# A change to a kernel

A Trainium2 kernel in Tile for eight cores. Each change is traced through the code before it is run; then its result is given, and at the end why.

## The inputs

From the reference program:

~~~python
D_MODEL = 1024
BATCH = 1
SEQ = 1024
DEPTH = 2
POOL_WINDOWS = (2, 4, 8, 16)
POOL_GROUP = D_MODEL // 8
POOL_WIDTH = POOL_GROUP * len(POOL_WINDOWS)
SSM_D_INNER = D_MODEL
SSM_HEAD_DIM = 64
SSM_HEADS = SSM_D_INNER // SSM_HEAD_DIM
SSM_GROUPS = 2
SSM_STATE = 128
SSM_CONV = 4
SSM_CHUNK = 128
SSM_CONV_DIM = SSM_D_INNER + 2 * SSM_GROUPS * SSM_STATE
EVEN_IN = POOL_WIDTH + SSM_D_INNER + SSM_CONV_DIM + SSM_HEADS
EVEN_MIX = POOL_WIDTH + SSM_D_INNER
FOX_HEADS = 8
FOX_HEAD_DIM = 64
FOX_WIDTH = FOX_HEADS * FOX_HEAD_DIM
MLA_HEADS = 8
MLA_NOPE = 64
MLA_ROPE = 32
MLA_V = 64
MLA_Q_RANK = 512
MLA_KV_RANK = 256
ROPE_THETA = 10000.0
ODD_IN = 3 * FOX_WIDTH + FOX_HEADS + MLA_Q_RANK + MLA_KV_RANK + MLA_ROPE
ODD_MIX = FOX_WIDTH + MLA_HEADS * MLA_V
ATTN_BLOCK = 128
D_FF = -(-8 * D_MODEL // (3 * 256)) * 256
DEEPNORM_ALPHA = (2 * DEPTH) ** 0.25
DEEPNORM_BETA = (8 * DEPTH) ** -0.25
N_EVEN = (DEPTH + 1) // 2
N_ODD = DEPTH // 2
LN_EPS = 1e-5
RMS_EPS = 1e-6
~~~

## The kernel

This version passes the check below. Parts that the changes do not touch are left out, as marked.

~~~python
from contextlib import ExitStack
import numpy as np
import ml_dtypes
import concourse.bass as bass
from concourse import mybir
BF = mybir.dt.bfloat16
H = mybir.dt.float16
F32 = mybir.dt.float32
ACT = mybir.ActivationFunctionType
OP = mybir.AluOpType
AX = mybir.AxisListType
ALPHA = float((2 * 2) ** 0.25)
G8 = [list(range(8))]
LN_EPS = 1e-5
RMS_EPS = 1e-6
BIG = -1.0e30
INFLIGHT = 3
NLOC = 6
def input_shard_spec():
    return {}
def _consts():
    b16 = ml_dtypes.bfloat16
# ... lines 23 to 25 left out
    tri = (i[:, None] <= i[None, :]).astype(np.float32)
# ... lines 27 to 34 left out
    band = np.zeros((2, 144, 4, 128), np.float32)
# ... lines 36 to 51 left out
def kernel(tc, ins, outs):
# ... lines 53 to 55 left out
    dr = {k: nc.inline_tensor(v, name="cst_" + k) for k, v in cst.items()}
    pid = nc.sync.partition_id()
    V, S, P, PE = nc.vector, nc.scalar, nc.gpsimd, nc.tensor
# ... lines 59 to 65 left out
    ):
        xbig = cm.tile([128, 8192], H, name="xbig")
        hr = [cm.tile([128, 8, 128], H, name="hr%d" % j) for j in range(2)]
        yo = cm.tile([128, 8, 128], H, name="yo")
        rdt = cm.tile([128, 8, 4], F32, name="rdt")
        rlf = cm.tile([128, 8, 1], F32, name="rlf")
# ... lines 72 to 79 left out
        free_sems = list(cc.sems)
        def exchange(*parts, mode="rearrange"):
            done = []
            for d, s_, pat in parts:
                sem = free_sems.pop(0)
                done.append((sem, cc.remote_dma_broadcast_einops(d, s_, remote_sem=sem, **{mode: pat}), d))
            trig = cc.triggers[-1]
            for sem, n, d in done:
                cc.wait_inc(sem, n, acquire=[d])
            return trig
        sb_even = tc.sbuf_pool(name="even", bufs=1)
        sb = sb_even.__enter__()
        def bank(shape=(128, 512), dt=F32, p=ppa):
            return p.tile(list(shape), dt, name="bank", tag="bank")
        def bankb(shape=(128, 512), dt=F32):
            return bank(shape, dt, ppb)
        wdma = []
        gate = [None]
        def wdep(inst):
            if len(wdma) >= INFLIGHT:
                tc.add_manual_dep(inst.ins, wdma[-INFLIGHT].ins.name,
                                  mybir.DependencyInfo(mybir.DependencyClass.Sync, mybir.DependencyReason.DATA),
                                  reason="bounded weight stream")
            if gate[0] is not None:
                tc.add_manual_dep(inst.ins, gate[0].ins.name,
                                  mybir.DependencyInfo(mybir.DependencyClass.Sync, mybir.DependencyReason.DATA),
                                  reason="weight stream held behind an exchange")
                gate[0] = None
            wdma.append(inst)
        def load_w(src, rows, c0, c1, r0=0, eng=None):
            n = c1 - c0 if isinstance(c0, int) else 256
            cols = slice(c0, c1) if isinstance(c0, int) else bass.ds(c0, n)
            t = wp.tile([128, rows, n], BF, name="w", tag="w")
            wdep((eng or nc.sync).dma_start(out=t[:], in_=src[r0 * 128:(r0 + rows) * 128, cols].rearrange("(k p) n -> p k n", p=128)))
            return t
        S.preload_act_table_set("natural_log_exp_and_others")
        W = ins["even_w_in"][0]
        w_c = load_w(W, 8, 2816, 3088, eng=nc.scalar)
        pk_ = cp.tile([128, 4, 128], BF, name="pk_")
        nc.scalar.dma_start(out=pk_[:], in_=dr["pk"][:, :].rearrange("p (a b) -> p a b", a=4))
        ident, trib, maskA, maskB = (pk_[:, j, :] for j in range(4))
        vec = cp.tile([32, 128], BF, name="vec")
        vcw = cp.tile([16, 128], BF, name="vcw")
        V.memset(vec[:], 0.0)
        V.memset(vcw[:], 0.0)
        mhalf = cp.tile([128, 1], F32, name="mhalf")
        V.memset(mhalf[:], -0.5)
        ones_b = cp.tile([128, 1], BF, name="ones_b")
        V.memset(ones_b[:], 1.0)
        ones_f = cp.tile([128, 128], F32, name="ones_f")
        V.memset(ones_f[:], 1.0)
        identh = cp.tile([128, 128], H, name="identh")
        V.tensor_copy(out=identh[:], in_=ident)
        tri = cp.tile([128, 128], F32, name="tri")
        V.tensor_copy(out=tri[:], in_=trib)
        xo = sb.tile([128, 1024], BF, name="xo")
        xh = sb.tile([16, 1024], BF, name="xh")
        x = ins["x"]
        nc.sync.dma_start(out=xo[:], in_=x[0, bass.ds(pid * 128, 128), :])
        w_b = load_w(W, 8, 2560, 2816)
        w_x = [load_w(W, 8, 1536, 1792)]
        cw, cb = ins["conv_w"][0], ins["conv_b"]
        grp = nc.s_assert_within(pid >> 2, 0, 1)
        offs = [pid * 128, grp * 128 + 1024, grp * 128 + 1280]
        for j in range(3):
# ... lines 145 to 147 left out
        dsk = cp.tile([128, 1], BF, name="dsk")
# ... lines 149 to 152 left out
        dtb = cp.tile([128, 16], BF, name="dtb")
        P.dma_start(out=dtb[:], in_=ins["dt_bias"][0:1, :].broadcast_to([128, 16]))
        alg = cp.tile([128, 16], BF, name="alg")
        P.dma_start(out=alg[:], in_=ins["a_log"][0:1, :].broadcast_to([128, 16]))
        sel = cp.tile([32, 16, 128], BF, name="sel")
        P.dma_start(out=sel[:], in_=dr["sel"][:, :].rearrange("p (a b) -> p a b", a=16))
        R_NW, R_PS, R_QN, R_KN = 0, 8, 12, 16
        def vrow(r, n, src):
            P.dma_start(out=vec[r:r + n, :], in_=src)
# ... lines 162 to 165 left out
        fgb = cp.tile([128, 8], BF, name="fgb")
        P.dma_start(out=fgb[:], in_=ins["fgate_b"][0:1, :].broadcast_to([128, 8]))
        w_fl = cp.tile([128, 8, 8], BF, name="w_fl")
        P.dma_start(out=w_fl[:], in_=ins["odd_w_in"][0][:, 1536:1544].rearrange("(k p) n -> p k n", p=128))
        def warm(n):
            wb = bank()
            for _ in range(n):
                PE.matmul(wb[:], ident, pk_[:], start=True, stop=True)
        xT = cm.tile([128, 8, 128], BF, name="xT0", tag="xT", bufs=2)
        xhT = cm.tile([128, 8, 16], BF, name="xhT")
        pb = bank([128, 8, 128], BF)
        for k in range(8):
            PE.transpose(pb[:, k, :], xo[:, k * 128:(k + 1) * 128], ident)
        V.tensor_copy(out=xT[:, 0:4, :], in_=pb[:, 0:4, :])
        S.copy(out=xT[:, 4:8, :], in_=pb[:, 4:8, :])
        sxbc = [sb.tile([128, 8, 128], H, name="sxbc%d" % j) for j in range(3)]
        pdt = bankb([128, 16])
        for k in range(8):
            PE.matmul(pdt[:], xT[:, k, :], w_c[:, k, 256:272], start=(k == 0), stop=(k == 7))
        sdt = sb.tile([128, 8, 4], F32, name="sdt")
        zt = sb.tile([128, 16], F32, name="zt")
        V.tensor_add(zt[:], pdt[:], dtb[:])
        za = sb.tile([128, 16], F32, name="za")
        V.scalar_tensor_tensor(out=za[:], in0=zt[:], scalar=-1.0, in1=zt[:], op0=OP.mult, op1=OP.max)
        S.activation(za[:], za[:], ACT.Exp, scale=-1.0)
        S.activation(za[:], za[:], ACT.Ln, bias=1.0)
        ea = sb.tile([128, 16], F32, name="ea")
        S.activation(ea[:], alg[:], ACT.Exp)
        V.scalar_tensor_tensor(out=sdt[:, :, 0:2], in0=zt[:].rearrange("p (s e) -> p s e", e=2), scalar=0.0,
                               in1=za[:].rearrange("p (s e) -> p s e", e=2), op0=OP.max, op1=OP.add)
        V.scalar_tensor_tensor(out=sdt[:, :, 2:4], in0=sdt[:, :, 0:2], scalar=-1.0,
                               in1=ea[:].rearrange("p (s e) -> p s e", e=2), op0=OP.mult, op1=OP.mult)
# ... lines 198 to 202 left out
        for m in (2, 3, 0, 1):
            typ, g = 1 + m // 2, m % 2
            eng = V.tensor_copy if g == 0 else S.copy
            eng(out=sxbc[typ][:, 4 * g:4 * g + 4, :], in_=pbc[:, m:m + 1, :].broadcast_to([128, 4, 128]))
        exchange(*[(cin[j], sxbc[j][:], "R p S t -> S p R t") for j in (1, 2)])
        pv_ = bankb([128, 16], BF)
        PE.transpose(pv_[:], vcw[:], pk_[0:16, 0, 0:16])
        colc = cp.tile([128, 16], F32, name="colc")
        V.tensor_copy(out=colc[:], in_=pv_[:])
        diag = cp.tile([128, 12, 128], BF, name="diag")
# ... lines 213 to 215 left out
        def in_x(m):
            for k in range(8):
                PE.matmul(pxs[m // 4][:, m % 4, :], w_x[m // 2][:, k, (m % 2) * 128:(m % 2) * 128 + 128], xT[:, k, :], start=(k == 0), stop=(k == 7))
        def evac_x(j):
            V.tensor_copy(out=sxbc[0][:, 4 * j:4 * j + 2, :], in_=pxs[j][:, 0:2, :])
            S.copy(out=sxbc[0][:, 4 * j + 2:4 * j + 4, :], in_=pxs[j][:, 2:4, :])
# ... lines 222 to 228 left out
        ah2 = sb.tile([128, 2, 16], BF, name="ah2")
        V.tensor_copy(out=ah2[:, 0, :], in_=pac[:])
# ... lines 231 to 233 left out
        ahl = sb.tile([32, 128], BF, name="ahl")
        V.tensor_copy(out=ahl[:], in_=pat[:])
        nahl = sb.tile([32, 128], BF, name="nahl")
        V.tensor_scalar(nahl[:], pat[:], -1.0, None, OP.mult)
        in_x(6)
        in_x(7)
        evac_x(1)
        gate[0] = exchange((cin[0], sxbc[0][:], "R p S t -> S p R t"))
        dtc = sb.tile([128, 16], F32, name="dtc")
        V.tensor_copy(out=dtc[:].rearrange("p (c h) -> p c h", h=2), in_=rdt[:, :, 0:2])
        dskf = cp.tile([128, 1], F32, name="dskf")
        V.tensor_copy(out=dskf[:], in_=dsk[:])
        E = sb.tile([128, 8, 2, 128], BF, name="E")
        ELf = sb.tile([128, 8, 2], F32, name="ELf")
        L = sb.tile([128, 8, 2, 128], BF, name="L")
# ... lines 249 to 260 left out
        dd = sb.tile([128, 16], F32, name="dd")
        V.tensor_tensor(dd[:].unsqueeze(2), dtc[:].unsqueeze(2), L[:].rearrange("p c h t -> p (c h) t")[:, :, 127:128], OP.mult)
        w_z += [load_w(W, 8, 512 + 256 * j, 768 + 256 * j) for j in range(1, 4)]
        nc.sync.dma_start(out=xh[:], in_=x[0, bass.ds(((pid + 7) % 8) * 128 + 112, 16), :])
        w_u = [load_w(W, 4, 0, 512, 4 * j) for j in range(2)]
        band = cp.tile([128, 4, 128], BF, name="band")
        bandh = cp.tile([16, 4, 128], BF, name="bandh")
        fst = nc.s_assert_within((pid + 7) >> 3, 0, 1)
        nc.sync.dma_start(out=band[:], in_=dr["band"][bass.ds(fst, 1), 0:128, :].rearrange("o p (g t) -> (o p) g t", g=4))
        nc.sync.dma_start(out=bandh[:], in_=dr["band"][bass.ds(fst, 1), 128:144, :].rearrange("o p (g t) -> (o p) g t", g=4))
        poolw = cp.tile([128, 4, 128], BF, name="poolw")
        nc.sync.dma_start(out=poolw[:], in_=ins["pool_w"][0].rearrange("g c d -> c g d"))
        wo = [load_w(ins["even_w_out"][0], 2, 0, 1024, 2 * j) for j in range(6)]
        rope = cp.tile([128, 32], F32, name="rope")
        nc.sync.dma_start(out=rope[:], in_=dr["rope"][bass.ds(pid * 128, 128), :])
        cv = [sb.tile([128, 1024], H, name="cv%d" % j) for j in range(3)]
# ... lines 277 to 288 left out
        Bt = sb.tile([128, 8, 128], BF, name="Bt", tag="sxbc1")
        xdt = sb.tile([128, 8, 2, 64], BF, name="xdt")
        xdd = sb.tile([128, 8, 2, 64], BF, name="xdd", tag="sxbc2")
        xsT = sb.tile([128, 8, 128], BF, name="xsT")
        cbm = sb.tile([128, 8, 128], BF, name="cbm")
        M = sb.tile([128, 8, 2, 128], BF, name="M")
        Ce = sb.tile([128, 8, 2, 128], BF, name="Ce")
# ... lines 296 to 298 left out
        V.tensor_copy(out=Bt[:], in_=pt[:])
# ... lines 300 to 304 left out
        S.copy(out=xsT[:], in_=pt2[:])
# ... lines 306 to 310 left out
        for q in range(2):
# ... lines 312 to 315 left out
            S.copy(out=cbm[:, 4 * q:4 * q + 4, :], in_=pcb[:])
        def z_group(j):
            pz = bankb([128, 4, 128])
            for m in range(4):
                for k in range(8):
                    PE.matmul(pz[:, m, :], w_z[2 * j + m // 2][:, k, (m % 2) * 128:(m % 2) * 128 + 128], xT[:, k, :], start=(k == 0), stop=(k == 7))
            return pz
        def silu_z(j, pz):
            S.activation(sz[:, 4 * j:4 * j + 4, :], pz[:], ACT.Silu)
        def mmul(q):
            s_ = slice(4 * q, 4 * q + 4)
            V.tensor_tensor(M[:, s_, :, :], L[:, s_, :, :], cbm[:, s_, :].unsqueeze(2).broadcast_to([128, 4, 2, 128]), OP.mult)
        sz = sb.tile([128, 8, 128], H, name="sz")
        szw = sb.tile([128, 8, 128], H, name="szw")
        hst = [sb.tile([128, 2, 64], F32, name="hst%d" % c, tag="hst", bufs=2) for c in range(8)]
        hb = [sb.tile([128, 2, 64], BF, name="hb%d" % c) for c in range(8)]
        psts = []
        def states(q):
            pst = bank([128, 4, 2, 64])
            for i in range(4 - q):
                c = 4 * q + i
                PE.matmul(pst[:, i, :, :], Bt[:, c, :], xdd[:, c, :, :], start=True, stop=True)
            psts.append(pst)
        def step(c):
            if c == 0:
                V.tensor_copy(out=hst[1][:], in_=psts[0][:, 0, :, :])
            else:
                for h in range(2):
                    V.scalar_tensor_tensor(out=hst[c + 1][:, h, :], in0=hst[c][:, h, :], scalar=ELf[:, c, h:h + 1],
                                           in1=psts[c // 4][:, c % 4, h, :], op0=OP.mult, op1=OP.add)
            S.copy(out=hb[c + 1][:], in_=hst[c + 1][:])
        ysrc = sb.tile([128, 8, 128], H, name="ysrc", tag="sxbc0")
        def y_out(q):
            py = bank([128, 4, 128])
            for i in range(4):
                c = 4 * q + i
                for h in range(2):
                    o = py[64 * h:64 * h + 64, i, :]
                    if c > 0:
                        PE.matmul(o, hb[c][:, h, :], Ce[:, c, h, :], start=True, stop=False)
                    PE.matmul(o, xdt[:, c, h, :], M[:, c, h, :], start=(c == 0), stop=True)
            V.scalar_tensor_tensor(out=ysrc[:, 4 * q:4 * q + 4, :].rearrange("p a t -> p (a t)"),
                                   in0=xs[:, 512 * q:512 * q + 512], scalar=dskf[:, 0:1],
                                   in1=py[:].rearrange("p a t -> p (a t)"), op0=OP.mult, op1=OP.add)
        pz0 = z_group(0)
        states(0)
# ... lines 362 to 364 left out
        for c in (1, 2, 3):
            step(c)
        silu_z(0, pz0)
        mmul(1)
        for c in (4, 5, 6):
            step(c)
        pz1 = z_group(1)
        silu_z(1, pz1)
        pu = bankb()
        for k in range(8):
            PE.matmul(pu[:], xT[:, k, :], w_u[k // 4][:, k % 4, :], start=(k == 0), stop=(k == 7))
        ut = sb.tile([128, 512], H, name="ut")
        S.copy(out=ut[:], in_=pu[:])
        y_out(0)
        y_out(1)
        yr = yo
        exchange((yr[:], ysrc[:], "R p S t -> S p R t"))
        pvb = bankb([128, 32], BF)
        PE.transpose(pvb[:], vec[:], pk_[0:32, 0, 0:32])
        col = cp.tile([128, 32], F32, name="col")
        V.tensor_copy(out=col[:], in_=pvb[:])
        P.tensor_tensor(szw[:], sz[:], col[:, R_NW:R_NW + 8].unsqueeze(2).broadcast_to([128, 8, 128]), OP.mult)
        pb2 = bankb([128, 8, 16], BF)
        for k in range(8):
            PE.transpose(pb2[:, k, :], xh[:, k * 128:(k + 1) * 128], pk_[0:16, 0, 0:16])
        V.tensor_copy(out=xhT[:], in_=pb2[:])
        puh = bankb([16, 512])
        for k in range(8):
            PE.matmul(puh[:], xhT[:, k, :], w_u[k // 4][:, k % 4, :], start=(k == 0), stop=(k == 7))
        uh = sb.tile([16, 512], H, name="uh")
        S.copy(out=uh[:], in_=puh[:])
        pd = bankb([128, 4, 128])
        for g in range(4):
            PE.matmul(pd[:, g, :], ut[:, g * 128:(g + 1) * 128], band[:, g, :], start=True, stop=False)
            PE.matmul(pd[:, g, :], uh[:, g * 128:(g + 1) * 128], bandh[:, g, :], start=False, stop=True)
        dT = sb.tile([128, 4, 128], H, name="dT")
        S.copy(out=dT[:], in_=pd[:])
        pyp = bankb([128, 4, 128])
        for g in range(4):
            PE.matmul(pyp[:, g, :], poolw[:, g, :], dT[:, g, :], start=True, stop=True)
        ypT = sb.tile([128, 4, 128], H, name="ypT")
        V.tensor_tensor(ypT[:], pyp[:], col[:, R_PS:R_PS + 4].unsqueeze(2).broadcast_to([128, 4, 128]), OP.mult)
        base = cm.tile([128, 1024], F32, name="base", tag="xr", bufs=2)
        for hf in range(2):
            pm = bankb()
            for g in range(4):
                PE.matmul(pm[:], ypT[:, g, :], wo[g // 2][:, g % 2, hf * 512:hf * 512 + 512], start=(g == 0), stop=(g == 3))
            V.scalar_tensor_tensor(out=base[:, hf * 512:hf * 512 + 512], in0=xo[:, hf * 512:hf * 512 + 512],
                                   scalar=ALPHA, in1=pm[:], op0=OP.mult, op1=OP.add)
        def rstd_of(dst, src, eps, scale=1.0):
            V.tensor_scalar(dst, src, scale, eps, OP.mult, OP.add)
            P.tensor_tensor(dst, dst, mhalf[:], OP.pow)
        def load_gb(g_row, b_row):
            rows = []
            for nm_, src_row in (("gb", g_row), ("bb", b_row)):
                t = cm.tile([128, 1024], H, name=nm_, tag="bcr", bufs=2)
                P.dma_start(out=t[:], in_=src_row.broadcast_to([128, 1024]))
                rows.append(t)
            return rows
        def ln_stats(st):
            mv = cm.tile([128, 2], F32, name="mv", bufs=2)
            V.bn_aggr(out=mv[:], in_=st[:].rearrange("p a b -> p (a b)"))
            rs = cm.tile([128, 1], F32, name="rs", bufs=2)
            rstd_of(rs[:], mv[:, 1:2], LN_EPS)
            return mv, rs
        def layer_norm(r, st, gb, bb):
            pbs = [bank([128, 4, 128], F32) for _ in range(2)]
            for c in range(8):
                PE.matmul(pbs[c // 4][:, c % 4, :], bb[:, c * 128:c * 128 + 128], identh[:], start=(c % 4 == 0), stop=False)
            warm(8)
            mv, rs = ln_stats(st)
            rg = cm.tile([128, 1024], H, name="rg")
            for hf in range(2):
                s_ = slice(hf * 512, hf * 512 + 512)
                V.tensor_tensor(rg[:, s_], r[:, s_], gb[:, s_], OP.mult)
            dg = cm.tile([128, 2, 128], H, name="dg")
            V.tensor_scalar(dg[:, 0, :], identh[:], rs[:, 0:1], None, OP.mult)
            nb = cm.tile([128, 1], F32, name="nb", bufs=2)
            V.scalar_tensor_tensor(out=nb[:], in0=mv[:, 0:1], scalar=-1.0, in1=rs[:], op0=OP.mult, op1=OP.mult)
            V.tensor_scalar(dg[:, 1, :], identh[:], nb[:, 0:1], None, OP.mult)
            xT = cm.tile([128, 8, 128], H, name="xT", tag="xT", bufs=2)
            for c in range(8):
                PE.matmul(pbs[c // 4][:, c % 4, :], rg[:, c * 128:c * 128 + 128], dg[:, 0, :], start=False, stop=False)
                PE.matmul(pbs[c // 4][:, c % 4, :], gb[:, c * 128:c * 128 + 128], dg[:, 1, :], start=False, stop=(c % 4 == 3))
            V.tensor_copy(out=xT[:, 0:4, :], in_=pbs[0][:])
            S.copy(out=xT[:, 4:8, :], in_=pbs[1][:])
            def residual():
                n = cm.tile([128, 1024], H, name="n")
                S.activation(n[:], r[:], ACT.Identity, scale=rs[:, 0:1], bias=nb[:, 0:1])
                xr = cm.tile([128, 1024], F32, name="xr", tag="xr", bufs=2)
                P.tensor_tensor(xr[:], n[:], gb[:], OP.mult)
                P.tensor_tensor(xr[:], xr[:], bb[:], OP.add)
                return xr
            return xT, residual
        def final_norm(r, st, gb, bb):
            mv, rs = ln_stats(st)
            nb = cm.tile([128, 1], F32, name="nb", bufs=2)
            V.scalar_tensor_tensor(out=nb[:], in0=mv[:, 0:1], scalar=-1.0, in1=rs[:], op0=OP.mult, op1=OP.mult)
            y = cm.tile([128, 1024], BF, name="y", tag="xr", bufs=2)
            n = cm.tile([128, 1024], H, name="n")
            S.activation(n[:, 512:], r[:, 512:], ACT.Identity, scale=rs[:, 0:1], bias=nb[:, 0:1])
            V.tensor_scalar(n[:, 0:512], r[:, 0:512], rs[:, 0:1], nb[:, 0:1], OP.mult, OP.add)
            for hf in range(2):
                s_ = slice(512 * hf, 512 * hf + 512)
                V.tensor_tensor(n[:, s_], n[:, s_], gb[:, s_], OP.mult)
                V.tensor_tensor(y[:, s_], n[:, s_], bb[:, s_], OP.add)
            return y
        def ffn(l, xT, residual):
            wgt, wup, wdn = ins["ffn_w_gate"][l], ins["ffn_w_up"][l], ins["ffn_w_down"][l]
            fp = tc.sbuf_pool(name="ffn%d" % l, bufs=1, reuse_waits="tile")
            fb = fp.__enter__()
            hs = [fb.tile([128, 8, 128], H, name="hs%d" % j) for j in range(2)]
            wl = [(load_w(wgt, 8, 256 * j, 256 * j + 256), load_w(wup, 8, 256 * j, 256 * j + 256)) for j in range(NLOC // 2)]
            off = pid * 256 + NLOC * 128
            wtp = (load_w(wgt, 8, off, None), load_w(wup, 8, off, None))
            wds = {f: load_w(wdn, 2, 0, 1024, f) for f in range(0, 8, 2)}
            gate[0] = exchange(*[(xa[j], xT[:, 4 * j:4 * j + 4, :], "R p k t -> S p R k t") for j in range(2)], mode="repeat")
            wds.update({f: load_w(wdn, 2, 0, 1024, f) for f in range(8, 22, 2)})
            xr = residual()
            nxt = load_gb(ins["ln_ffn_g"][l:l + 1, :], ins["ln_ffn_b"][l:l + 1, :])
            hT = cm.tile([128, NLOC, 128], H, name="hT")
            for j in range(NLOC // 2):
                wg, wu = wl[j]
                pg = bankb([128, 4, 128])
                for m in range(4):
                    w = wg if m < 2 else wu
                    for k in range(8):
                        PE.matmul(pg[:, m, :], w[:, k, (m % 2) * 128:(m % 2) * 128 + 128], xT[:, k, :], start=(k == 0), stop=(k == 7))
                sg = cm.tile([128, 512], H, name="sgt", bufs=2)
                sgv = sg[:, 0:256].rearrange("p (a t) -> p a t", a=2)
                S.activation(sgv, pg[:, 0:2, :], ACT.Silu)
                V.tensor_tensor(hT[:, 2 * j:2 * j + 2, :], sgv, pg[:, 2:4, :], OP.mult)
            pd = [bank(), bank()]
            def down(n_, f, lt, hf):
                PE.matmul(pd[hf][:], lt, wds[f - f % 2][:, f % 2, hf * 512:hf * 512 + 512], start=(n_ == 0), stop=(n_ == 21))
            for f in range(NLOC):
                for hf in range(2):
                    down(f, f, hT[:, f, :], hf)
            for m in range(2):
                for hf in range(2):
                    pg = [bank([128, 4, 128]), bankb([128, 4, 128])]
                    for k in range(8):
                        for i in range(2):
                            PE.matmul(pg[i][:], wtp[i][:, k, m * 128:m * 128 + 128], xa[k // 4][:, 4 * hf:4 * hf + 4, k % 4, :],
                                      start=(k == 0), stop=(k == 7))
                    sg = cm.tile([128, 512], H, name="sgt", bufs=2)
                    sgv = sg[:].rearrange("p (a t) -> p a t", a=4)
                    S.activation(sgv, pg[0][:], ACT.Silu)
                    V.tensor_tensor(hs[m][:, 4 * hf:4 * hf + 4, :], sgv, pg[1][:], OP.mult)
                exchange((hr[m][:], hs[m][:], "R p S t -> S p R t"))
            for R_ in range(8):
                for hf in range(2):
                    down(NLOC + R_, NLOC + 2 * R_, hr[0][:, R_, :], hf)
            for hf in range(2):
                for R_ in range(8):
                    down(NLOC + 8 + R_, NLOC + 2 * R_ + 1, hr[1][:, R_, :], hf)
            out_ = resid(pd, xr)
            fp.__exit__(None, None, None)
            return out_ + (nxt,)
        def resid(pd, xr, scale=None):
            r = cm.tile([128, 1024], H, name="r")
            st = cm.tile([128, 2, 6], F32, name="st", bufs=2)
            for hf in range(2):
                s_ = slice(hf * 512, hf * 512 + 512)
                if scale is None:
                    V.scalar_tensor_tensor(out=r[:, s_], in0=xr[:, s_], scalar=ALPHA, in1=pd[hf][:], op0=OP.mult, op1=OP.add)
                else:
                    V.scalar_tensor_tensor(out=r[:, s_], in0=pd[hf][:], scalar=scale, in1=xr[:, s_], op0=OP.mult, op1=OP.add)
                V.bn_stats(out=st[:, hf, :], in_=r[:, s_])
            return r, st
        gb0 = load_gb(ins["ln_mix_g"][0:1, :], ins["ln_mix_b"][0:1, :])
        y2 = sb.tile([128, 8, 128], H, name="y2")
        y1 = sb.tile([128, 8, 128], BF, name="y1")
        V.tensor_tensor(y2[:], yr[:], szw[:], OP.mult)
        V.tensor_tensor(y1[:], yr[:], sz[:], OP.mult)
        S.activation(y1[:], y1[:], ACT.Square)
        pd = [bank(), bank()]
        pss = bank([128, 1])
        for hf in range(2):
# ... lines 544 to 548 left out
        rsn = sb.tile([128, 1], F32, name="rsn")
        rstd_of(rsn[:], pss[:], RMS_EPS, 1.0 / 1024)
        r, st = resid(pd, base, rsn[:, 0:1])
        xT1, xr1 = layer_norm(r, st, *gb0)
        sb_even.__exit__(None, None, None)
        r, st, gb1 = ffn(0, xT1, xr1)
        xT2, res2 = layer_norm(r, st, *gb1)
        sb_odd = tc.sbuf_pool(name="odd", bufs=1, reuse_waits="tile")
        sb = sb_odd.__enter__()
        WO = ins["odd_w_in"][0]
# ... lines 559 to 565 left out
        sfx = sb.tile([128, 8, 196], BF, name="sfx")
        sml = sb.tile([128, 8, 258], H, name="sml")
# ... lines 568 to 570 left out
        DT = (BF, H)
        qTs = [sb.tile([128, 1024], DT[h], name="qT%d" % h) for h in range(2)]
        kTs = [sb.tile([128, 1024], DT[h], name="kT%d" % h) for h in range(2)]
# ... lines 574 to 586 left out
        slf = sb.tile([128, 8, 1], F32, name="slf")
        fz = sb.tile([128, 8], F32, name="fz")
        V.tensor_add(fz[:], pkv[:, 288:296], fgb[:])
        fa = sb.tile([128, 8], F32, name="fa")
        V.scalar_tensor_tensor(out=fa[:], in0=fz[:], scalar=-1.0, in1=fz[:], op0=OP.mult, op1=OP.max)
        S.activation(fa[:], fa[:], ACT.Exp, scale=-1.0)
        S.activation(fa[:], fa[:], ACT.Ln, bias=1.0)
        V.scalar_tensor_tensor(out=slf[:, :, 0], in0=fz[:], scalar=0.0, in1=fa[:], op0=OP.min, op1=OP.subtract)
        exchange((rlf[:], slf[:], "R p S e -> S p R e"))
        krf = sb.tile([128, 32], F32, name="krf")
        V.tensor_copy(out=krf[:], in_=pkv[:, 256:288])
        junk = sb.tile([128, 512], BF, name="junk")
        ssq = sb.tile([128, 2], F32, name="ssq")
        S.activation(junk[:, 0:256], pkv[:, 0:256], ACT.Square, scale=float(256 ** -0.5), accum_out=ssq[:, 1:2])
        S.activation(junk[:], pcq[:], ACT.Square, scale=float(512 ** -0.5), accum_out=ssq[:, 0:1])
        rsq = sb.tile([128, 2], F32, name="rsq")
        V.tensor_scalar(rsq[:], ssq[:], RMS_EPS, None, OP.add)
        P.tensor_tensor(rsq[:], rsq[:], mhalf[:].broadcast_to([128, 2]), OP.pow)
        kt_ = sb.tile([128, 64], F32, name="kt_")
        kro = sb.tile([128, 1, 32], BF, name="kro")
# ... lines 607 to 612 left out
        P.tensor_copy(out=sml[:, :, 160:192], in_=kro[:].broadcast_to([128, 8, 32]))
        cqn = sb.tile([128, 768], H, name="cqn")
        V.tensor_scalar(cqn[:, 0:512], pcq[:], rsq[:, 0:1], float(96 ** -0.5), OP.mult, OP.mult)
        V.tensor_scalar(cqn[:, 512:768], pkv[:, 0:256], rsq[:, 1:2], None, OP.mult)
        cqT = sb.tile([128, 6, 128], H, name="cqT")
        for j, w in enumerate((w_q, w_k, w_v)):
# ... lines 619 to 623 left out
            elif j == 1:
# ... lines 625 to 628 left out
                V.tensor_tensor(cqT[:], ptc[:], col[:, R_QN:R_QN + 6].unsqueeze(2).broadcast_to([128, 6, 128]), OP.mult)
            else:
                S.copy(out=sfx[:, :, 130:194], in_=pq[:])
        exchange((rfx, sfx[:], "R p S e -> S p R e"))
        qrf = sb.tile([128, 8, 32], F32, name="qrf")
# ... lines 634 to 647 left out
        rt = sb.tile([128, 8, 64], F32, name="rt")
# ... lines 649 to 652 left out
        V.tensor_tensor(sml[:, :, 64:80], rt[:, :, 0:16], rt[:, :, 16:32], OP.subtract)
        P.tensor_tensor(sml[:, :, 80:96], rt[:, :, 32:48], rt[:, :, 48:64], OP.add)
        gate[0] = exchange((rml, sml[:], "R p S e -> S p R e"))
        xr2 = res2()
        gb2 = load_gb(ins["ln_mix_g"][1:2, :], ins["ln_mix_b"][1:2, :])
        wout = []
        OW = ins["odd_w_out"][0]
        for j in range(4):
            t = wp.tile([128, 2, 1024], BF, name="w", tag="w")
            for hh in range(2):
                wdep(nc.sync.dma_start(out=t[64 * hh:64 * hh + 64, :, :],
                                       in_=OW[512 * hh + 128 * j:512 * hh + 128 * j + 128, :].rearrange("(r p) n -> p r n", p=64)))
            wout.append(t)
        lfx = sb.tile([128, 8], F32, name="lfx")
        V.memset(lfx[:, 0:1], 0.0)
        for c in range(1, 8):
            V.tensor_add(lfx[:, c:c + 1], lfx[:, c - 1:c], rlf[:, c - 1, :])
        pf = bank([128, 8])
        PE.matmul(pf[:], tri[:], rlf[:].rearrange("p r e -> p (r e)"), start=True, stop=False)
        PE.matmul(pf[:], ones_f[:], lfx[:], start=False, stop=True)
        fhl = sb.tile([128, 8, 2], BF, name="fhl")
        V.tensor_scalar(fhl[:, :, 0], pf[:], -1.0, None, OP.mult)
        V.scalar_tensor_tensor(out=fhl[:, :, 1], in0=pf[:], scalar=-1.0, in1=fhl[:, :, 0], op0=OP.mult, op1=OP.subtract)
        osrc = sb.tile([128, 8, 128], H, name="osrc")
        SRC, IDN, KR, V0 = (rfx, rml), (ident, identh[:]), (66, 96), (130, 192)
        mx = [sb.tile([128, 8, 2], F32, name="mx%d" % h) for h in range(2)]
        nm = [sb.tile([128, 8], F32, name="nm%d" % h) for h in range(2)]
        nhl = [sb.tile([128, 8, 2], DT[h], name="nhl%d" % h) for h in range(2)]
        PTs = [[sb.tile([128, 4 + 4 * c, 512], BF, name="PT%d%d" % (h, c)) for c in range(2)] for h in range(2)]
        def load_heads(h):
            dk, src = (64, 96)[h], SRC[h]
            if h == 0:
                V.tensor_copy(out=rfx[:, :, 128:130], in_=fhl[:])
            pk, pq = bank([128, 8, 128], DT[h]), bank([128, 8, 128], DT[h])
            for c in range(8):
                PE.transpose(pk[0:KR[h], c, :], src[:, c, dk:dk + KR[h]], IDN[h])
            for c in range(8):
                PE.transpose(pq[0:dk, c, :], src[:, c, 0:dk], IDN[h])
            S.copy(out=kTs[h][0:KR[h], :], in_=pk[0:KR[h], :, :].rearrange("p c t -> p (c t)"))
            V.tensor_copy(out=qTs[h][0:dk, :], in_=pq[0:dk, :, :].rearrange("p c t -> p (c t)"))
        def pass1(h, i, c):
            n = min(512, (i + 1) * 128 - c * 512)
            p1 = bankb()
            dg = (c == i // 4)
            PE.matmul(p1[:, 0:n], qTs[h][0:KR[h], i * 128:i * 128 + 128], kTs[h][0:KR[h], c * 512:c * 512 + n], start=True, stop=not dg)
            if dg:
                PE.matmul(p1[:, n - 128:n], ident, maskA, start=False, stop=True)
            V.reduce_max(out=mx[h][:, i, c:c + 1], in_=p1[:, 0:n], axis=AX.X)
        def neg_max(h, c):
            s_ = slice(4 * c, 4 * c + 4)
            if c:
                V.tensor_tensor(mx[h][:, s_, 0], mx[h][:, s_, 0], mx[h][:, s_, 1], OP.max)
            V.tensor_scalar(nhl[h][:, s_, 0], mx[h][:, s_, 0], -1.0, None, OP.mult)
            V.scalar_tensor_tensor(out=nhl[h][:, s_, 1], in0=mx[h][:, s_, 0], scalar=-1.0, in1=nhl[h][:, s_, 0], op0=OP.mult, op1=OP.subtract)
        def aug(h, c):
            pm = bank([128, 4, 128], DT[h])
            for ii in range(4):
                PE.transpose(pm[96:98, ii, :], nhl[h][:, 4 * c + ii, :], IDN[h], tile_position=(0, 96))
            S.copy(out=qTs[h][96:98, 512 * c:512 * c + 512], in_=pm[96:98, :, :].rearrange("p c t -> p (c t)"))
        def pass2(h, c, j):
            qs = max(j * 128, c * 512)
            n = (c + 1) * 512 - qs
            dg = (j * 128 >= c * 512)
            p2 = bank()
            PE.matmul(p2[:, 0:n], kTs[h][0:98, j * 128:j * 128 + 128], qTs[h][0:98, qs:qs + n], start=True, stop=not dg)
            if dg:
                PE.matmul(p2[:, 0:128], ident, maskB, start=False, stop=True)
            S.activation(PTs[h][c][:, j, qs - 512 * c:512], p2[:, 0:n], ACT.Exp)
        def pv(h, c):
            po = bank([128, 4, 128])
            for ii in range(4):
                i = 4 * c + ii
                for j in range(i + 1):
                    PE.matmul(po[:, ii, 0:65], PTs[h][c][:, j, ii * 128:ii * 128 + 128], SRC[h][:, j, V0[h]:V0[h] + 65], start=(j == 0), stop=(j == i))
            return po
        def norm(h, c, po):
            rc = sb.tile([128, 4, 1], F32, name="rc", bufs=2)
            V.reciprocal(rc[:], po[:, :, 64:65])
            V.tensor_tensor(osrc[:, 4 * c:4 * c + 4, 64 * h:64 * h + 64], po[:, :, 0:64], rc[:].broadcast_to([128, 4, 64]), OP.mult)
        late = [(i, c) for i in range(4, 8) for c in range(2)]
# ... lines 733 to 736 left out
        for j in range(3):
            pass1(0, *late[j])
        aug(0, 0)
        for j in range(4):
            pass2(0, 0, j)
            pass1(0, *late[3 + j])
        pass1(0, *late[7])
        neg_max(0, 1)
        po = pv(0, 0)
        load_heads(1)
        norm(0, 0, po)
        for i in range(3):
            pass1(1, i, 0)
        aug(0, 1)
        pass1(1, 3, 0)
        neg_max(1, 0)
        for j in range(8):
            pass2(0, 1, j)
            if j == 5:
                aug(1, 0)
            if 1 < j < 5:
                pass1(1, *late[j - 2])
        po = pv(0, 1)
        for j in range(4):
            pass2(1, 0, j)
            pass1(1, *late[3 + j])
        norm(0, 1, po)
        pass1(1, *late[7])
        neg_max(1, 1)
        po = pv(1, 0)
        aug(1, 1)
        norm(1, 0, po)
        for j in range(8):
            pass2(1, 1, j)
        norm(1, 1, pv(1, 1))
        orc = yo
        exchange((orc[:], osrc[:], "R p S e -> S p R e"))
        po = bank([128, 8, 128], H)
        oT = sb.tile([128, 8, 128], H, name="oT")
        for c in range(8):
            PE.transpose(po[:, c, :], orc[:, c, :], identh[:])
        V.tensor_copy(out=oT[:, 0:4, :], in_=po[:, 0:4, :])
        S.copy(out=oT[:, 4:8, :], in_=po[:, 4:8, :])
        pd = [bank(), bank()]
        for hf in range(2):
            for c in range(8):
                PE.matmul(pd[hf][:], oT[:, c, :], wout[c // 2][:, c % 2, hf * 512:hf * 512 + 512], start=(c == 0), stop=(c == 7))
        r, st = resid(pd, xr2)
        xT3, xr3 = layer_norm(r, st, *gb2)
        sb_odd.__exit__(None, None, None)
        r, st, (gb, bb) = ffn(1, xT3, xr3)
        y = final_norm(r, st, gb, bb)
        exchange(*[(yall[hf], y[:, 256 * hf:256 * hf + 256], "R p c -> S p R c") for hf in range(4)], mode="repeat")
        for hf in range(4):
# ... lines 791 to 793 left out
~~~

## The check

Each version is built for the chip and then run in the instruction-level simulator with its race detector on. The run must end, and the outputs must be finite and agree with the reference within bounds. A version can fail by a data race, a semaphore race, a deadlock, NaN or inf, wrong values, a read of memory that it has not written, or a refusal by the build. The simulator fills memory that was never written with NaN and refuses most reads of bytes that still belong to an earlier tile. Tile gives a tile its slot at its first write; tiles of one tag take their slots in the order in which the code first writes them, while other ready work may be reordered; a deadlock over slots is found when the kernel is built.

## Change 1, to the kernel above

~~~diff
--- before.py
+++ after.py
@@ -136,6 +136,12 @@
         xh = sb.tile([16, 1024], BF, name="xh")
         x = ins["x"]
         nc.sync.dma_start(out=xo[:], in_=x[0, bass.ds(pid * 128, 128), :])
+        nc.sync.dma_start(out=xh[:], in_=x[0, bass.ds(((pid + 7) % 8) * 128 + 112, 16), :])
+        band = cp.tile([128, 4, 128], BF, name="band")
+        bandh = cp.tile([16, 4, 128], BF, name="bandh")
+        fst = nc.s_assert_within((pid + 7) >> 3, 0, 1)
+        nc.sync.dma_start(out=band[:], in_=dr["band"][bass.ds(fst, 1), 0:128, :].rearrange("o p (g t) -> (o p) g t", g=4))
+        nc.sync.dma_start(out=bandh[:], in_=dr["band"][bass.ds(fst, 1), 128:144, :].rearrange("o p (g t) -> (o p) g t", g=4))
         w_b = load_w(W, 8, 2560, 2816)
         w_x = [load_w(W, 8, 1536, 1792)]
         cw, cb = ins["conv_w"][0], ins["conv_b"]
@@ -172,12 +178,19 @@
             for _ in range(n):
                 PE.matmul(wb[:], ident, pk_[:], start=True, stop=True)
         xT = cm.tile([128, 8, 128], BF, name="xT0", tag="xT", bufs=2)
-        xhT = cm.tile([128, 8, 16], BF, name="xhT")
         pb = bank([128, 8, 128], BF)
         for k in range(8):
             PE.transpose(pb[:, k, :], xo[:, k * 128:(k + 1) * 128], ident)
         V.tensor_copy(out=xT[:, 0:4, :], in_=pb[:, 0:4, :])
         S.copy(out=xT[:, 4:8, :], in_=pb[:, 4:8, :])
+        xp = sb.tile([128, 8, 4, 128], H, name="xp")
+        def pool_x(k, eng):
+            pq = bankb([128, 4, 128])
+            PE.matmul(pq[:], xo[:, k * 128:k * 128 + 128], band[:], start=True, stop=False)
+            PE.matmul(pq[:], xh[:, k * 128:k * 128 + 128], bandh[:], start=False, stop=True)
+            eng(out=xp[:, k, :, :], in_=pq[:])
+        pool_x(0, V.tensor_copy)
+        pool_x(1, V.tensor_copy)
         sxbc = [sb.tile([128, 8, 128], H, name="sxbc%d" % j) for j in range(3)]
         pdt = bankb([128, 16])
         for k in range(8):
@@ -205,6 +218,8 @@
             eng = V.tensor_copy if g == 0 else S.copy
             eng(out=sxbc[typ][:, 4 * g:4 * g + 4, :], in_=pbc[:, m:m + 1, :].broadcast_to([128, 4, 128]))
         exchange(*[(cin[j], sxbc[j][:], "R p S t -> S p R t") for j in (1, 2)])
+        pool_x(2, S.copy)
+        pool_x(3, S.copy)
         pv_ = bankb([128, 16], BF)
         PE.transpose(pv_[:], vcw[:], pk_[0:16, 0, 0:16])
         colc = cp.tile([128, 16], F32, name="colc")
@@ -235,6 +250,7 @@
         V.tensor_copy(out=ahl[:], in_=pat[:])
         nahl = sb.tile([32, 128], BF, name="nahl")
         V.tensor_scalar(nahl[:], pat[:], -1.0, None, OP.mult)
+        pool_x(4, S.copy)
         in_x(6)
         in_x(7)
         evac_x(1)
@@ -261,13 +277,7 @@
         dd = sb.tile([128, 16], F32, name="dd")
         V.tensor_tensor(dd[:].unsqueeze(2), dtc[:].unsqueeze(2), L[:].rearrange("p c h t -> p (c h) t")[:, :, 127:128], OP.mult)
         w_z += [load_w(W, 8, 512 + 256 * j, 768 + 256 * j) for j in range(1, 4)]
-        nc.sync.dma_start(out=xh[:], in_=x[0, bass.ds(((pid + 7) % 8) * 128 + 112, 16), :])
         w_u = [load_w(W, 4, 0, 512, 4 * j) for j in range(2)]
-        band = cp.tile([128, 4, 128], BF, name="band")
-        bandh = cp.tile([16, 4, 128], BF, name="bandh")
-        fst = nc.s_assert_within((pid + 7) >> 3, 0, 1)
-        nc.sync.dma_start(out=band[:], in_=dr["band"][bass.ds(fst, 1), 0:128, :].rearrange("o p (g t) -> (o p) g t", g=4))
-        nc.sync.dma_start(out=bandh[:], in_=dr["band"][bass.ds(fst, 1), 128:144, :].rearrange("o p (g t) -> (o p) g t", g=4))
         poolw = cp.tile([128, 4, 128], BF, name="poolw")
         nc.sync.dma_start(out=poolw[:], in_=ins["pool_w"][0].rearrange("g c d -> c g d"))
         wo = [load_w(ins["even_w_out"][0], 2, 0, 1024, 2 * j) for j in range(6)]
@@ -357,60 +367,52 @@
             V.scalar_tensor_tensor(out=ysrc[:, 4 * q:4 * q + 4, :].rearrange("p a t -> p (a t)"),
                                    in0=xs[:, 512 * q:512 * q + 512], scalar=dskf[:, 0:1],
                                    in1=py[:].rearrange("p a t -> p (a t)"), op0=OP.mult, op1=OP.add)
-        pz0 = z_group(0)
+        for k in (5, 6, 7):
+            pool_x(k, S.copy)
         states(0)
         states(1)
         step(0)
         mmul(0)
         for c in (1, 2, 3):
             step(c)
-        silu_z(0, pz0)
+        pz0 = z_group(0)
         mmul(1)
-        for c in (4, 5, 6):
-            step(c)
-        pz1 = z_group(1)
-        silu_z(1, pz1)
-        pu = bankb()
-        for k in range(8):
-            PE.matmul(pu[:], xT[:, k, :], w_u[k // 4][:, k % 4, :], start=(k == 0), stop=(k == 7))
-        ut = sb.tile([128, 512], H, name="ut")
-        S.copy(out=ut[:], in_=pu[:])
-        y_out(0)
-        y_out(1)
-        yr = yo
-        exchange((yr[:], ysrc[:], "R p S t -> S p R t"))
         pvb = bankb([128, 32], BF)
         PE.transpose(pvb[:], vec[:], pk_[0:32, 0, 0:32])
         col = cp.tile([128, 32], F32, name="col")
-        V.tensor_copy(out=col[:], in_=pvb[:])
-        P.tensor_tensor(szw[:], sz[:], col[:, R_NW:R_NW + 8].unsqueeze(2).broadcast_to([128, 8, 128]), OP.mult)
-        pb2 = bankb([128, 8, 16], BF)
-        for k in range(8):
-            PE.transpose(pb2[:, k, :], xh[:, k * 128:(k + 1) * 128], pk_[0:16, 0, 0:16])
-        V.tensor_copy(out=xhT[:], in_=pb2[:])
-        puh = bankb([16, 512])
-        for k in range(8):
-            PE.matmul(puh[:], xhT[:, k, :], w_u[k // 4][:, k % 4, :], start=(k == 0), stop=(k == 7))
-        uh = sb.tile([16, 512], H, name="uh")
-        S.copy(out=uh[:], in_=puh[:])
+        for c in (4, 5):
+            step(c)
+        silu_z(0, pz0)
+        step(6)
+        y_out(0)
         pd = bankb([128, 4, 128])
         for g in range(4):
-            PE.matmul(pd[:, g, :], ut[:, g * 128:(g + 1) * 128], band[:, g, :], start=True, stop=False)
-            PE.matmul(pd[:, g, :], uh[:, g * 128:(g + 1) * 128], bandh[:, g, :], start=False, stop=True)
+            for k in range(8):
+                PE.matmul(pd[:, g, :], w_u[k // 4][:, k % 4, g * 128:g * 128 + 128], xp[:, k, g, :], start=(k == 0), stop=(k == 7))
+        y_out(1)
+        early0 = [(load_w(ins["ffn_w_gate"][0], 8, 256 * j, 256 * j + 256), load_w(ins["ffn_w_up"][0], 8, 256 * j, 256 * j + 256)) for j in range(2)]
+        yr = yo
+        gate[0] = exchange((yr[:], ysrc[:], "R p S t -> S p R t"))
+        V.tensor_copy(out=col[:], in_=pvb[:])
         dT = sb.tile([128, 4, 128], H, name="dT")
         S.copy(out=dT[:], in_=pd[:])
+        pz1 = z_group(1)
         pyp = bankb([128, 4, 128])
         for g in range(4):
             PE.matmul(pyp[:, g, :], poolw[:, g, :], dT[:, g, :], start=True, stop=True)
         ypT = sb.tile([128, 4, 128], H, name="ypT")
         V.tensor_tensor(ypT[:], pyp[:], col[:, R_PS:R_PS + 4].unsqueeze(2).broadcast_to([128, 4, 128]), OP.mult)
+        silu_z(1, pz1)
+        for j in range(2):
+            s_ = slice(4 * j, 4 * j + 4)
+            P.tensor_tensor(szw[:, s_], sz[:, s_], col[:, R_NW + 4 * j:R_NW + 4 * j + 4].unsqueeze(2).broadcast_to([128, 4, 128]), OP.mult)
         base = cm.tile([128, 1024], F32, name="base", tag="xr", bufs=2)
+        pms = []
         for hf in range(2):
             pm = bankb()
             for g in range(4):
                 PE.matmul(pm[:], ypT[:, g, :], wo[g // 2][:, g % 2, hf * 512:hf * 512 + 512], start=(g == 0), stop=(g == 3))
-            V.scalar_tensor_tensor(out=base[:, hf * 512:hf * 512 + 512], in0=xo[:, hf * 512:hf * 512 + 512],
-                                   scalar=ALPHA, in1=pm[:], op0=OP.mult, op1=OP.add)
+            pms.append(pm)
         def rstd_of(dst, src, eps, scale=1.0):
             V.tensor_scalar(dst, src, scale, eps, OP.mult, OP.add)
             P.tensor_tensor(dst, dst, mhalf[:], OP.pow)
@@ -448,9 +450,9 @@
                 PE.matmul(pbs[c // 4][:, c % 4, :], gb[:, c * 128:c * 128 + 128], dg[:, 1, :], start=False, stop=(c % 4 == 3))
             V.tensor_copy(out=xT[:, 0:4, :], in_=pbs[0][:])
             S.copy(out=xT[:, 4:8, :], in_=pbs[1][:])
+            n = cm.tile([128, 1024], H, name="n")
+            S.activation(n[:], r[:], ACT.Identity, scale=rs[:, 0:1], bias=nb[:, 0:1])
             def residual():
-                n = cm.tile([128, 1024], H, name="n")
-                S.activation(n[:], r[:], ACT.Identity, scale=rs[:, 0:1], bias=nb[:, 0:1])
                 xr = cm.tile([128, 1024], F32, name="xr", tag="xr", bufs=2)
                 P.tensor_tensor(xr[:], n[:], gb[:], OP.mult)
                 P.tensor_tensor(xr[:], xr[:], bb[:], OP.add)
@@ -469,12 +471,13 @@
                 V.tensor_tensor(n[:, s_], n[:, s_], gb[:, s_], OP.mult)
                 V.tensor_tensor(y[:, s_], n[:, s_], bb[:, s_], OP.add)
             return y
-        def ffn(l, xT, residual):
+        def ffn(l, xT, residual, early=()):
             wgt, wup, wdn = ins["ffn_w_gate"][l], ins["ffn_w_up"][l], ins["ffn_w_down"][l]
             fp = tc.sbuf_pool(name="ffn%d" % l, bufs=1, reuse_waits="tile")
             fb = fp.__enter__()
             hs = [fb.tile([128, 8, 128], H, name="hs%d" % j) for j in range(2)]
-            wl = [(load_w(wgt, 8, 256 * j, 256 * j + 256), load_w(wup, 8, 256 * j, 256 * j + 256)) for j in range(NLOC // 2)]
+            wl = list(early)
+            wl += [(load_w(wgt, 8, 256 * j, 256 * j + 256), load_w(wup, 8, 256 * j, 256 * j + 256)) for j in range(len(wl), NLOC // 2)]
             off = pid * 256 + NLOC * 128
             wtp = (load_w(wgt, 8, off, None), load_w(wup, 8, off, None))
             wds = {f: load_w(wdn, 2, 0, 1024, f) for f in range(0, 8, 2)}
@@ -538,6 +541,9 @@
         V.tensor_tensor(y2[:], yr[:], szw[:], OP.mult)
         V.tensor_tensor(y1[:], yr[:], sz[:], OP.mult)
         S.activation(y1[:], y1[:], ACT.Square)
+        for hf in range(2):
+            V.scalar_tensor_tensor(out=base[:, hf * 512:hf * 512 + 512], in0=xo[:, hf * 512:hf * 512 + 512],
+                                   scalar=ALPHA, in1=pms[hf][:], op0=OP.mult, op1=OP.add)
         pd = [bank(), bank()]
         pss = bank([128, 1])
         for hf in range(2):
@@ -551,7 +557,7 @@
         r, st = resid(pd, base, rsn[:, 0:1])
         xT1, xr1 = layer_norm(r, st, *gb0)
         sb_even.__exit__(None, None, None)
-        r, st, gb1 = ffn(0, xT1, xr1)
+        r, st, gb1 = ffn(0, xT1, xr1, early0)
         xT2, res2 = layer_norm(r, st, *gb1)
         sb_odd = tc.sbuf_pool(name="odd", bufs=1, reuse_waits="tile")
         sb = sb_odd.__enter__()
@@ -629,6 +635,16 @@
                 V.tensor_tensor(cqT[:], ptc[:], col[:, R_QN:R_QN + 6].unsqueeze(2).broadcast_to([128, 6, 128]), OP.mult)
             else:
                 S.copy(out=sfx[:, :, 130:194], in_=pq[:])
+        lfx = sb.tile([128, 8], F32, name="lfx")
+        V.memset(lfx[:, 0:1], 0.0)
+        for c in range(1, 8):
+            V.tensor_add(lfx[:, c:c + 1], lfx[:, c - 1:c], rlf[:, c - 1, :])
+        pf = bank([128, 8])
+        PE.matmul(pf[:], tri[:], rlf[:].rearrange("p r e -> p (r e)"), start=True, stop=False)
+        PE.matmul(pf[:], ones_f[:], lfx[:], start=False, stop=True)
+        fhl = sb.tile([128, 8, 2], BF, name="fhl")
+        V.tensor_scalar(fhl[:, :, 0], pf[:], -1.0, None, OP.mult)
+        V.scalar_tensor_tensor(out=fhl[:, :, 1], in0=pf[:], scalar=-1.0, in1=fhl[:, :, 0], op0=OP.mult, op1=OP.subtract)
         exchange((rfx, sfx[:], "R p S e -> S p R e"))
         qrf = sb.tile([128, 8, 32], F32, name="qrf")
         for j in range(2):
@@ -653,7 +669,6 @@
         V.tensor_tensor(sml[:, :, 64:80], rt[:, :, 0:16], rt[:, :, 16:32], OP.subtract)
         P.tensor_tensor(sml[:, :, 80:96], rt[:, :, 32:48], rt[:, :, 48:64], OP.add)
         gate[0] = exchange((rml, sml[:], "R p S e -> S p R e"))
-        xr2 = res2()
         gb2 = load_gb(ins["ln_mix_g"][1:2, :], ins["ln_mix_b"][1:2, :])
         wout = []
         OW = ins["odd_w_out"][0]
@@ -663,16 +678,6 @@
                 wdep(nc.sync.dma_start(out=t[64 * hh:64 * hh + 64, :, :],
                                        in_=OW[512 * hh + 128 * j:512 * hh + 128 * j + 128, :].rearrange("(r p) n -> p r n", p=64)))
             wout.append(t)
-        lfx = sb.tile([128, 8], F32, name="lfx")
-        V.memset(lfx[:, 0:1], 0.0)
-        for c in range(1, 8):
-            V.tensor_add(lfx[:, c:c + 1], lfx[:, c - 1:c], rlf[:, c - 1, :])
-        pf = bank([128, 8])
-        PE.matmul(pf[:], tri[:], rlf[:].rearrange("p r e -> p (r e)"), start=True, stop=False)
-        PE.matmul(pf[:], ones_f[:], lfx[:], start=False, stop=True)
-        fhl = sb.tile([128, 8, 2], BF, name="fhl")
-        V.tensor_scalar(fhl[:, :, 0], pf[:], -1.0, None, OP.mult)
-        V.scalar_tensor_tensor(out=fhl[:, :, 1], in0=pf[:], scalar=-1.0, in1=fhl[:, :, 0], op0=OP.mult, op1=OP.subtract)
         osrc = sb.tile([128, 8, 128], H, name="osrc")
         SRC, IDN, KR, V0 = (rfx, rml), (ident, identh[:]), (66, 96), (130, 192)
         mx = [sb.tile([128, 8, 2], F32, name="mx%d" % h) for h in range(2)]
@@ -688,8 +693,9 @@
                 PE.transpose(pk[0:KR[h], c, :], src[:, c, dk:dk + KR[h]], IDN[h])
             for c in range(8):
                 PE.transpose(pq[0:dk, c, :], src[:, c, 0:dk], IDN[h])
-            S.copy(out=kTs[h][0:KR[h], :], in_=pk[0:KR[h], :, :].rearrange("p c t -> p (c t)"))
-            V.tensor_copy(out=qTs[h][0:dk, :], in_=pq[0:dk, :, :].rearrange("p c t -> p (c t)"))
+            for c in range(0, 8, 4):
+                S.copy(out=kTs[h][0:KR[h], c * 128:c * 128 + 512], in_=pk[0:KR[h], c:c + 4, :].rearrange("p c t -> p (c t)"))
+                (V.tensor_copy if h == 0 else S.copy)(out=qTs[h][0:dk, c * 128:c * 128 + 512], in_=pq[0:dk, c:c + 4, :].rearrange("p c t -> p (c t)"))
         def pass1(h, i, c):
             n = min(512, (i + 1) * 128 - c * 512)
             p1 = bankb()
@@ -738,39 +744,38 @@
             pass1(0, *late[j])
         aug(0, 0)
         for j in range(4):
+            pass1(0, *late[3 + j])
             pass2(0, 0, j)
-            pass1(0, *late[3 + j])
         pass1(0, *late[7])
         neg_max(0, 1)
-        po = pv(0, 0)
         load_heads(1)
-        norm(0, 0, po)
+        norm(0, 0, pv(0, 0))
         for i in range(3):
             pass1(1, i, 0)
         aug(0, 1)
         pass1(1, 3, 0)
         neg_max(1, 0)
-        for j in range(8):
+        for j in range(3):
             pass2(0, 1, j)
-            if j == 5:
-                aug(1, 0)
-            if 1 < j < 5:
-                pass1(1, *late[j - 2])
-        po = pv(0, 1)
+            pass1(1, *late[j])
+        aug(1, 0)
+        for j in range(3, 8):
+            pass2(0, 1, j)
+            pass1(1, *late[j])
+        neg_max(1, 1)
         for j in range(4):
             pass2(1, 0, j)
-            pass1(1, *late[3 + j])
-        norm(0, 1, po)
-        pass1(1, *late[7])
-        neg_max(1, 1)
-        po = pv(1, 0)
+        po1 = pv(0, 1)
         aug(1, 1)
-        norm(1, 0, po)
+        po2 = pv(1, 0)
         for j in range(8):
             pass2(1, 1, j)
+        norm(0, 1, po1)
+        norm(1, 0, po2)
         norm(1, 1, pv(1, 1))
         orc = yo
         exchange((orc[:], osrc[:], "R p S e -> S p R e"))
+        xr2 = res2()
         po = bank([128, 8, 128], H)
         oT = sb.tile([128, 8, 128], H, name="oT")
         for c in range(8):
~~~

### Trace

1. The hunks in order.
 - (a) The `xh`, `band`, `bandh` loads move ahead of `w_b` on `nc.sync`.
 - (b) `xhT` is dropped. `xp` [128,8,4,128] H joins `sb`. `pool_x` uses one `bankb` per k, for k = 0..7 at four places.
 - (c) The old load block is removed.
 - (d) The z, u and y part is reordered: `pz0`, `pvb`, `pd`, `pz1`, `pyp`, two `pm` in `ppb`. `early0` (four tiles of tag "w") moves ahead of the `yr` exchange, whose trigger goes to `gate[0]`. `szw` is done in halves.
 - (e) `n` is computed inside `layer_norm`.
 - (f) `ffn` takes `early`.
 - (g) `base` is written after `y1`.
 - (h) `lfx`, `pf`, `fhl` move before the `rfx` exchange.
 - (i) `xr2 = res2()` moves from before `gb2` to after the `orc` exchange.
 - (j) `load_heads` copies in halves, and the attention order changes.

2. Hunks (a) and (c): who writes `xh`, `band`, `bandh` before the first read? Their three DMAs stand ahead of `pool_x(0, ...)`, with unchanged sources and shapes. `fst` is 0 for pid 0 and 1 for pid 1 to 7, as before. Closed.

3. `pool_x`, legality. `PE.matmul(pq[:], xo[:, k * 128:...], band[:], start=True, stop=False)` has K=128, M=128, N=4·128=512 fp32, which is 2048 B, exactly one bank. The second matmul has K=16 (`xh` against `bandh`) into the same 512 columns and accumulates. Only one group opens in that bank, so no other `first_mm` clears its bits. The evacuation writes `xp[:, k, :, :]`, shape [128,4,128], from a bank of the same shape. k=0,1 go on V; 2,3, then 4, then 5,6,7 go on S. All eight are written before the `pd` matmuls read them.

4. The algebra. Before: u = xᵀ-tile·W, then `pd[:, g]` = uᵀ·band. Now `xp[d, k, g, t]` = Σ_s x[s, 128k+d]·band[s, g, t], and `pd[c, g, t]` = Σ_k Σ_d `w_u[k // 4][d, k % 4, 128g+c]`·xp. For g=0,k=0: `w_u[0][:, 0, 0:128]`. For g=2,k=5: `w_u[1][:, 1, 256:384]`. For g=3,k=7: `w_u[1][:, 3, 384:512]`. `load_w(W, 4, 0, 512, 4 * j)` gives [128,4,512], so the indices fit. The order of two linear maps is exchanged; the result is the same apart from rounding in H (fp16). BF stationary with H moving already occurs in the gate matmuls on `xT`. In `pd`, each g runs k=0..7 before the next start. A start clears the bank's bits but not its data, as the Trainium skill's PSUM page states, so finished groups survive. Values hold.

5. The `ppb` banks. `pz0`, then `pvb`, then `pd` are first written in that order; could a slot cycle arise? `pz0` is freed by `silu_z(0, pz0)`, ahead of `pd` in code. `pvb` is freed by `V.tensor_copy(out=col[:], in_=pvb[:])`, which needs only `pvb`. `pd` is freed by `dT`. Then `pz1`, `pyp`, `pm`, `pm`: both `pms` live until `base`, which needs `xo` and nothing from a later `bankb`. The next printed `bankb` is in `ffn`. Two live banks need two slots, and the old order of `pvb` beside others needed as many. Lines 213-215, 222-228 and 544-548 are left out. `pool_x(4)` sits between `in_x` calls, but its evacuation depends on no later matmul. No cycle on printed lines.

6. `col` is copied after the exchange. Its readers `ypT`, the two `szw` halves and, much later, `cqT` follow. The halves j=0,1 take columns `R_NW+0..3` and `R_NW+4..7`, writing slices 0:4 and 4:8, which covers the tile. The P operands `szw`, `sz`, `col` are all SBUF. `sz` second half comes from `silu_z(1, pz1)`, placed just before. `base` on V has one PSUM input, `pms[hf][:]`, which is legal.

7. `early0` and the gate. Tag "w" order was ..., `wo` ×6, then `wl` gate/up for j=0,1,2, `wtp`, `wds`. Now j=0,1 come from `early0` and j=2 from `range(len(wl), 3)`. The sequence of tiles is identical, so the tag's slots are taken in the same order. Could an early load wait for a slot that only the `yr` exchange frees, in front of that exchange? Counting: `w_c`, `w_b`, four `w_x`, four `w_z`, two `w_u`, six `wo` make 18, and early tiles are 19 to 22. A `wp` of 10 or more slots makes them wait at most on `w_u`-or-older tiles (22−10=12), all read by work independent of the exchange. The count is in left-out lines; however `ffn` holds 11 `wds` tiles, with seven loaded before the first `down`, alongside `wl` and `wtp`, which suggests more than ten.

8. The gate itself: the `cin[0]` trigger is consumed by `w_z += ...`, so `gate[0]` is None when `yr` sets it. The first load in `ffn(0)` consumes it, before `ffn` sets it again. No overwritten gate. The exchange trigger needs `ysrc`, not that load.

9. `n` moved into `layer_norm`: its inputs `r`, `rs`, `nb` are written above it. Successive `n` tiles are read by `xr1`, `xr2`, `xr3`, each traced before the next `n` is written. Fine.

10. `res2` moved behind `gb2`. Tag "bcr" has `bufs=2`. `gb1` fills both slots, and `gb2 = load_gb(...)` now precedes the reads `P.tensor_tensor(xr[:], n[:], gb[:], OP.mult)` and `... bb[:], OP.add)` of `gb1`. Is the old row overwritten? No: a slot is freed only after all accessors of its tile, and the tile takes its slot at its first write. Is it a deadlock? The `gb2` DMAs wait for `res2`. `res2` needs `n` (done), `gb1` (loaded during `ffn(0)`) and an "xr" slot (`base` and `xr1` are both read by then). Nothing in `res2` needs `gb2`. Both sit on P's queue, with the DMA earlier in code, so strict code order on P would lock. Other ready work may be reordered, so the two P operations can be placed ahead of the blocked DMA. `gb2` is first read in `layer_norm(r, st, *gb2)`, after `resid(pd, xr2)`. No cycle in the dependencies, but this is the point of greatest risk.

11. `lfx` and `pf` earlier: `rlf` is received by `exchange((rlf[:], slf[:], ...))`, whose wait is above. Its sends depend on `slf` alone, so no core waits on `rfx` first. The `fhl` write into `rfx[:, :, 128:130]` stays in `load_heads`, after the exchange.

12. Attention. h=0: `late[0..2]`, then 3..6, then 7, then `neg_max(0, 1)`. h=1: `i` 0..3, `neg_max(1, 0)`, `late[0..2]`, `aug(1, 0)`, `late[3..7]`, `neg_max(1, 1)`, then `aug(1, 1)`, and only then `pass2(1, 1, j)`. `pass2(1, 0, j)` follows `aug(1, 0)`. `pass2(0, 1, j)` follows `aug(0, 1)`. Every `pv` follows its `pass2`. `po1`, `po2` stay live over eight `p2` banks of `ppa`; if a `p2` lacks a slot, `norm` needs only its own `po` and can run. The half copies in `load_heads` cover 0:512 and 512:1024.

13. Remote buffers: may a peer write `yo` with `orc` while `yr` is still read? A peer sends `orc` after receiving this core's `rml`, which follows `y1` and `y2` through `ffn(0)`. Unchanged and closed.

14. Space: `xp` adds 8192 B; `ut` (1024), `uh` (1024), `xhT` (256) go, net 5888 B. The total cannot be formed from printed lines.

15. Weighing: no certain fault. The riskiest access is the late read of `gb1` behind `gb2`, closed by release after all readers and by `res2` needing nothing of `gb2`. Next are a lock on P there and SBUF space. The forecast is a pass.

Verdict before the run: it passes the check (chance of passing: 66 in 100).

### Result

The version deadlocked.

~~~text
concourse.bass_interp.DeadlockException: Deadlock detected!
Tile gb_1455 (needed by I-1456, InstDMACopy from kernel.py::423) is waiting for a slot of tag 'bcr' of pool 'cm' (bufs=2); all of that tag's slots are held by bb_960, gb_958.
If the tiles on a line above must be live at the same time, raise bufs= for their tag or give some of them another tag.
Core 0, ins I-1458, InstDMACopy from kernel.py::423 deadlocked waiting for instruction I-1456, InstDMACopy from kernel.py::423 to start in instruction I-1458
Core 0, ins I-1825, InstRemoteDMABroadcastHostgenTriggerAnt from kernel.py::85 deadlocked waiting for instruction I-1458, InstDMACopy from kernel.py::423 to start in instruction I-1825
Core 0, ins I-1826, InstRemoteWaitInc from kernel.py::88 deadlocked waiting for instruction I-1825, InstRemoteDMABroadcastHostgenTriggerAnt from kernel.py::85 to complete in instruction I-1826
Core 0, ins I-1828, InstTensorTensor from kernel.py::457 deadlocked waiting for instruction I-1826, InstRemoteWaitInc from kernel.py::88 to start in instruction I-1828
Core 0, ins I-1829, InstTensorTensor from kernel.py::458 deadlocked waiting for instruction I-1828, InstTensorTensor from kernel.py::457 to complete in instruction I-1829
Core 0, ins I-1832, InstMatmult from kernel.py::782 deadlocked waiting for instruction I-1826, InstRemoteWaitInc from kernel.py::88 to complete in instruction I-1832
Core 0, ins I-1833, InstMatmult from kernel.py::782 deadlocked waiting for instruction I-1826, InstRemoteWaitInc from kernel.py::88 to complete in instruction I-1833
Core 0, ins I-1833, InstMatmult from kernel.py::782 deadlocked waiting for instruction I-1832, InstMatmult from kernel.py::782 to start in instruction I-1833
Core 0, ins I-1834, InstMatmult from concourse/kerne
~~~

## Trying a fix

Tile `gb_1455`, filled by I-1456, waits for a "bcr" slot. `gb_958` and `bb_960`, the rows `gb1` from `ffn(0)`, hold both. Their last readers are the two `P.tensor_tensor` calls of `residual()`, I-1828 and I-1829 at lines 457 and 458. The change moved `xr2 = res2()` behind the `orc` exchange and left `gb2 = load_gb(...)` ahead of it. The message chains starts along P: I-1458, the second `load_gb` DMA, waits for I-1456, trigger I-1825 for I-1458, I-1826 for I-1825, and I-1828 for I-1826. That closes the ring; step 10 saw it and wrongly trusted reordering. The text is cut after I-1833. A repair must put the readers ahead of the DMAs. Moving `gb2` behind `res2()` keeps the late residual; in `ffn`, `load_gb` already follows `residual()`.

~~~diff
--- before.py
+++ after.py
@@ -670,5 +670,4 @@
         P.tensor_tensor(sml[:, :, 80:96], rt[:, :, 32:48], rt[:, :, 48:64], OP.add)
         gate[0] = exchange((rml, sml[:], "R p S e -> S p R e"))
-        gb2 = load_gb(ins["ln_mix_g"][1:2, :], ins["ln_mix_b"][1:2, :])
         wout = []
         OW = ins["odd_w_out"][0]
@@ -777,4 +776,5 @@
         exchange((orc[:], osrc[:], "R p S e -> S p R e"))
         xr2 = res2()
+        gb2 = load_gb(ins["ln_mix_g"][1:2, :], ins["ln_mix_b"][1:2, :])
         po = bank([128, 8, 128], H)
         oT = sb.tile([128, 8, 128], H, name="oT")
~~~

With both readers of `gb1` ahead of the new DMAs, the slots free without anything behind `gb2`, and the `orc` trigger no longer waits for them. `gb2` is still loaded before `layer_norm(r, st, *gb2)` reads it. No tile or byte is added, and the weight gate is untouched. The message names only tag "bcr". A race or wrong value hidden by the deadlock remains the main risk, and a smaller one than a clean run. Chance of passing: 88 in 100.

The patched version passed the check.

The run confirms that moving `gb2` behind `res2()` cures the deadlock for the check; the patched version was not run on a chip. It gives up loading these rows ahead of attention. "A repair must put the readers ahead" is too strong: the message also offers more bufs or another tag. "Chains starts along P" is wrong for I-1826, which waits for I-1825 "to complete", and no queue is named. "Step 10 saw it" is too much: that step saw the two loads and the two readers on P, but not the ring through the exchange trigger. No other printed place needs mending.

## Why change 1 failed

A tile of a full tag gets its slot only after the last readers of an earlier tile of that tag, so, unless another slot of the tag can come free, nothing (data or a fixed order on their engine) may hold those readers behind anything that waits for the new tile's first write. The rule comes from Tile's giving a slot at the first write and freeing it only after all accessors of its tile.

Before the change, `xr2 = res2()` stood directly above `gb2 = load_gb(...)`, and that order protected the lines.

`res2` needs nothing that the exchange delivers: `cc.wait_inc` by default holds no engine, and `residual()` touches no acquire buffer. Its edge to that entry is therefore one of place in the build's order; that this is Pool's own order is likely.

On a chip. The build stops while the instructions are being ordered, so no program exists and nothing reaches a chip.

The trace in hindsight. Step 10 went wrong. It found the right pair and wrote that "strict code order on P would lock", then closed it with "the two P operations can be placed ahead of the blocked DMA".

It checked only data: `n`, `gb1` and an "xr" slot. It did not ask what the move had put in front of the `residual()` operations, `exchange((orc[:], osrc[:], ...))`. Letting reordering rescue that was an assumption, not a line. Step 15 repeats the error where it calls the late read "closed".

Step 7 argued `wp`'s size from tile counts, which proves no bound; the patched version keeps those loads and passes. It also miscounted: all eleven `wds` loads, four and then seven, stand before the first `down`. Step 5's remark that the old order needed as many banks has no printed line behind it, since the old copy of `pvb` followed its transpose with no other bank taken between. The moved "xr" write was checked rightly.

To carry over. When the last readers of a full tag's tiles are moved later, check that nothing in front of them waits for the first write of that tag's next tiles. Keeping the readers ahead of that write in code is one way to ensure it. Do not count on reordering past an exchange trigger to free the slots, as this message shows.
